# A change to a kernel

A Trainium2 kernel in Tile. Each change is traced through the code before it is run; then its result is given, and at the end why.

## The inputs

From the reference program:

~~~python
D_MODEL = 1024
BATCH = 1
SEQ = 256
DEPTH = 2
DEC_BATCH = 8
DEC_SEQ = 8
PAST_LEN = 2048
PAGE_SIZE = 128
N_POOL_GROUPS = 4
POOL_WINDOWS = (2, 4, 8, 16)
POOL_WIDTH = D_MODEL
POOL_GROUP_DIM = POOL_WIDTH // N_POOL_GROUPS
POOL_BUF = max(POOL_WINDOWS) - 1
CONV_WIDTH = D_MODEL
CONV_KERNEL = 31
CONV_BUF = CONV_KERNEL - 1
N_MEM = 256
XATTN_HEADS = 4
XATTN_HEAD_DIM = D_MODEL // XATTN_HEADS
XATTN_WIDTH = XATTN_HEADS * XATTN_HEAD_DIM
N_BRANCHES = 3
D_FF = 2816
EPS = 1e-6
IN_COLS = POOL_WIDTH + 2 * CONV_WIDTH + XATTN_WIDTH + N_BRANCHES * D_MODEL
kernel_name = "hybrid_pool_conv_xattn_macaron_decoder_step"
_drawn_inputs = setup_inputs
def setup_inputs(seed: int = 0) -> dict:
    key = jax.random.key(seed)
    ks = jax.random.split(key, 32)
    f32 = jnp.float32
    def nrm(k, shape, scale):
        return jax.random.normal(k, shape, f32) * scale
    def gain(k, shape):
        return 1.0 + 0.05 * jax.random.normal(k, shape, f32)
    return {
        "x_prompt": nrm(ks[0], (BATCH, SEQ, D_MODEL), 1.0),
        "x_sample": nrm(ks[1], (DEC_BATCH, DEC_SEQ, D_MODEL), 1.0),
        "mem_prompt": nrm(ks[2], (BATCH, N_MEM, D_MODEL), 1.0),
        "state_pool": nrm(ks[3], (DEPTH, DEC_BATCH, POOL_BUF, POOL_WIDTH), 1.0),
        "state_conv": nrm(ks[4], (DEPTH, DEC_BATCH, CONV_BUF, CONV_WIDTH), 0.5),
        "cache_mem_k": nrm(ks[5], (DEPTH, DEC_BATCH, N_MEM, XATTN_HEADS, XATTN_HEAD_DIM), 1.0),
        "cache_mem_v": nrm(ks[6], (DEPTH, DEC_BATCH, N_MEM, XATTN_HEADS, XATTN_HEAD_DIM), 1.0),
        "ffn1_norm": gain(ks[7], (DEPTH, D_MODEL)),
        "ffn1_w_gu": nrm(ks[8], (DEPTH, D_MODEL, 2 * D_FF), D_MODEL ** -0.5),
        "ffn1_w_down": nrm(ks[9], (DEPTH, D_FF, D_MODEL), D_FF ** -0.5),
        "mix_norm": gain(ks[10], (DEPTH, D_MODEL)),
        "w_in": nrm(ks[11], (DEPTH, D_MODEL, IN_COLS), D_MODEL ** -0.5),
        "mem_norm": gain(ks[12], (DEPTH, D_MODEL)),
        "w_mem_kv": nrm(ks[13], (DEPTH, D_MODEL, 2 * XATTN_WIDTH), D_MODEL ** -0.5),
        "w_pool": nrm(ks[14], (DEPTH, N_POOL_GROUPS, POOL_GROUP_DIM, POOL_GROUP_DIM), POOL_GROUP_DIM ** -0.5),
        "pool_scale": 0.5 + 0.1 * jax.random.normal(ks[15], (DEPTH, POOL_WIDTH), f32),
        "w_dw": nrm(ks[16], (DEPTH, CONV_KERNEL, CONV_WIDTH), CONV_KERNEL ** -0.5),
        "b_dw": nrm(ks[17], (DEPTH, CONV_WIDTH), 0.02),
        "conv_ln_g": gain(ks[18], (DEPTH, CONV_WIDTH)),
        "conv_ln_b": nrm(ks[19], (DEPTH, CONV_WIDTH), 0.02),
        "w_pw": nrm(ks[20], (DEPTH, CONV_WIDTH, D_MODEL), CONV_WIDTH ** -0.5),
        "w_out": nrm(ks[21], (DEPTH, D_MODEL, D_MODEL), D_MODEL ** -0.5),
        "ffn2_norm": gain(ks[22], (DEPTH, D_MODEL)),
        "ffn2_w_gu": nrm(ks[23], (DEPTH, D_MODEL, 2 * D_FF), D_MODEL ** -0.5),
        "ffn2_w_down": nrm(ks[24], (DEPTH, D_FF, D_MODEL), D_FF ** -0.5),
        "final_norm": gain(ks[25], (D_MODEL,)),
    }
def setup_inputs(seed=0):
    import zlib
    import numpy as np
    out = dict(_drawn_inputs(seed))
    spreads = {}
    factors = {'b_dw': 2.994, 'conv_ln_b': 6.845}
    for name, (base, spread) in spreads.items():
        noise = np.random.default_rng([zlib.crc32(name.encode()), seed]).standard_normal(out[name].shape)
        drawn = base * np.exp(spread * noise) if base else spread * noise
        out[name] = __import__('jax').numpy.asarray(drawn.astype(out[name].dtype))
    for name, factor in factors.items():
        out[name] = (out[name] * factor).astype(out[name].dtype)
    return out
~~~

## The kernel

This version passes the check below. Parts that the changes do not touch are left out, as marked.

~~~python
from contextlib import ExitStack
import concourse.bass as bass
import concourse.tile as tile
from concourse import mybir
from concourse._compat import with_exitstack
F32 = mybir.dt.float32
F32R = mybir.dt.float32r
I32 = mybir.dt.int32
AF = mybir.ActivationFunctionType
ALU = mybir.AluOpType
AX = mybir.AxisListType
L = 2
P = 128
KB = 8
TP = 256
TS = 64
T = TP + TS
NJ = 22
NM = 256
POOLW = (2, 4, 8, 16)
CB = 30
PB = 15
TAPS = 31
ZW = CB + T + CB * 8
UW = PB + T + PB * 8
EPS = 1e-6
NRAW = 4
NW = 4
LA = 3
NBIG = 8
C_LEAD = 24
RC = 3.0
RN = 6.0
RS = 2.0
RP = 2
C_G1, C_GM, C_G2, C_GK, C_PS, C_BD, C_LG, C_LB, C_WD = 0, 8, 16, 24, 32, 40, 48, 56, 64
C_LAYER = 64 + TAPS * 8
C_GF = L * C_LAYER
C_CNT = C_GF + 8
C_ID = C_CNT + 64
C_ALL = C_ID + P
LP = (2 * NJ * 24 + 720) // 16
MP = NJ * 24 // 16
def stream_plan():
# ... lines 45 to 47 left out
    for l in range(L):
# ... lines 49 to 56 left out
        for g in range(4):
            nb += 32 + (4 if g else 0)
            at.setdefault((nb + C_LEAD) // 16, []).extend([("k", l, 2 * g), ("k", l, 2 * g + 1)])
        for b in range(1, 8, 2):
            nb += 16 + (4 if b == 1 else 0)
            at.setdefault((nb + C_LEAD) // 16, []).extend([("v", l, b - 1), ("v", l, b)])
        nb += 64 + 64 + 64
# ... lines 64 to 66 left out
    for n, c in enumerate(seq):
        items += at.get(n, [])
        items.append(("w", c))
    return items, seq
@with_exitstack
def trunk_kernel(
    ctx: ExitStack,
    tc: tile.TileContext,
    x_in: bass.AP,
# ... lines 76 to 80 left out
    sc_in: bass.AP,
    c_in: bass.AP,
    y_out: bass.AP,
    po_out: bass.AP,
    co_out: bass.AP,
    mk_out: bass.AP,
    mv_out: bass.AP,
):
    nc = tc.nc
    const = ctx.enter_context(tc.tile_pool(name="const", bufs=1))
    rawp = ctx.enter_context(tc.tile_pool(name="raw", bufs=NRAW))
    wp = ctx.enter_context(tc.tile_pool(name="w", bufs=NW))
    big = ctx.enter_context(tc.tile_pool(name="big", bufs=NBIG))
    tp = ctx.enter_context(tc.tile_pool(name="tmp", bufs=2))
    ps = ctx.enter_context(tc.tile_pool(name="ps", bufs=1, space=bass.MemoryType.PSUM))
    uid = [0]
    clk = {"pe": 0.0, "dve": 0.0, "pool": 0.0}
    class Timed:
        def __init__(self, engine, key, per, fixed):
            self.engine, self.key, self.per, self.fixed = engine, key, per, fixed
        def __getattr__(self, name):
            op = getattr(self.engine, name)
            def issue(*args, **kw):
                out = kw["out"] if "out" in kw else args[0]
                clk[self.key] += (self.fixed + self.per * out.free_size()) * 1e-3
                return op(*args, **kw)
            return issue
    dve = Timed(nc.vector, "dve", 1.04, 70.0)
    pool = Timed(nc.gpsimd, "pool", 2.2, 80.0)
    def nm(s):
        uid[0] += 1
        return f"{s}_{uid[0]}"
    def bigt(shape, dt, s):
        return big.tile([P] + shape, dt, name=nm(s), tag="big")
    def t320(s):
        return tp.tile([P, T], F32, name=nm(s), tag="t320", bufs=7)
    def psum(tag, bufs):
        return ps.tile([P, 512], F32, name=nm(tag), tag=tag, bufs=bufs)
    def pmm():
        return psum("mm", 3)
    wide = [0]
    def pwide():
        wide[0] += 1
        return pmm() if wide[0] % 5 in (1, 2, 3) else psum("cv", 2)
    def pst():
        return psum("st", 2)
    cst = const.tile([P, C_ALL], F32, name="cst")
    x = const.tile([P, KB, T], F32, name="x")
    nc.scalar.dma_start(cst[:, :8], c_in[:, :8])
    onesr = const.tile([P, P], F32R, name="ones")
    pool.memset(onesr[:, :].bitcast(F32), 1.0 / 1024.0)
    ones = onesr[:, :].bitcast(F32)
    ident = cst[:, C_ID:C_ID + P]
    kt = const.tile([P, KB, NM], F32, name="kt")
    rmem = const.tile([P, NM], F32, name="rmem")
    rmcol = const.tile([P, 2], F32, name="rmcol")
    def ccol(l, off, i):
        c = l * C_LAYER + off + i
        return cst[:, c:c + 1]
    items, seq = stream_plan()
    class Stream:
        def __init__(self):
            self.pos = 0
            self.live = 0
            self.raw = {}
            self.units = {}
            self.nsplit = 0
            self.nunits = 2 * len(seq)
            self.blk = 0
            self.tick = -1
            self.share = False
        def issue(self):
            while self.pos < len(items) and self.live < NRAW:
                it = items[self.pos]
                t = rawp.tile([P, 2048], F32, name=nm("raw"), tag="raw")
# ... lines 156 to 175 left out
        def piece(self, *it):
            assert it in self.raw, it
            return self.raw[it]
        def done(self, *it):
            del self.raw[it]
            self.live -= 1
            self.issue()
        def split(self, u):
            c, half = seq[u // 2], u % 2
            raw = self.piece("w", c)[:, half * 1024:half * 1024 + 1024]
            hi = wp.tile([P, 1024], F32R, name=nm("whi"), tag="whi")
            lo = wp.tile([P, 1024], F32R, name=nm("wlo"), tag="wlo")
            if self.share and u % 2 == 0:
                nc.scalar.copy(hi[:, :], raw)
                nc.scalar.mul(lo[:, :], raw, -1.0)
                nc.gpsimd.dma_start(lo[:, :], w_in[c][:, half * 1024:half * 1024 + 1024], accum_op=ALU.add)
            else:
                n = 512 if u == 0 else 1024
                for e in range(0, 1024, n):
                    h, r = hi[:, e:e + n], raw[:, e:e + n]
                    nc.scalar.copy(h, r)
                    dve.tensor_tensor(out=lo[:, e:e + n], in0=r, in1=h.bitcast(F32), op=ALU.subtract)
            self.units[u] = (hi, lo)
            if half == 1:
                self.done("w", c)
        def unit(self, u):
            while self.tick < u:
                self.tick += 1
                run_deferred()
                while self.nsplit < min(self.nunits, self.tick + LA + 1):
                    self.split(self.nsplit)
                    self.nsplit += 1
                pump()
                self.units.pop(self.tick - 2, None)
            return self.units[u]
        def block(self):
            u, i = divmod(self.blk, 8)
            self.blk += 1
            hi, lo = self.unit(u)
            return hi[:, i * P:i * P + P], lo[:, i * P:i * P + P]
    later = []
    def defer(fn, n=1):
        later.append([n, fn])
    def run_deferred():
        ready = []
        for d in later:
            d[0] -= 1
            if d[0] <= 0:
                ready.append(d)
        for d in ready:
            later.remove(d)
            d[1]()
    def flush():
        while later:
            run_deferred()
    side = {}
    def pump():
        clk["dve"] = max(clk["dve"], clk["pe"] - 2.0)
        clk["pool"] = max(clk["pool"], clk["pe"] - 2.0)
        for name in list(side):
            task = side[name]
            task[2] += task[1]
            while task[2] >= 1.0:
                task[2] -= 1.0
                if next(task[0], "end") == "end":
                    side.pop(name, None)
                    break
    def start(name, gen, rate):
        side[name] = [gen, rate, 0.0]
    def drain(name):
        if name in side:
            for _ in side[name][0]:
                pass
            side.pop(name, None)
    ws = Stream()
    def chain(out, xs, n):
        i, last = 0, len(xs) - 1
        while i <= last:
            m = min(8 - ws.blk % 8, last + 1 - i)
            blocks = [(xs[i + e], ws.block()) for e in range(m)]
            for e, ((xh, xl), (hi, lo)) in enumerate(blocks):
                nc.tensor.matmul(out, hi, xh, start=(i + e == 0), stop=False)
                nc.tensor.matmul(out, hi, xl, start=False, stop=False)
            for e, ((xh, xl), (hi, lo)) in enumerate(blocks):
                nc.tensor.matmul(out, lo, xh, start=False, stop=(i + e == last))
            clk["pe"] += 3 * m * (3 + n / 2.4) * 1e-3
            i += m
    def rsqrt_ops(ms, n, out, work=None):
        a, b, c, d = work or [t320("rx")[:, :n] for _ in range(4)]
        v = dve
        v.tensor_scalar(out=a, in0=ms, scalar1=EPS, scalar2=None, op0=ALU.add)
        v.tensor_scalar(out=b.bitcast(I32), in0=a.bitcast(I32), scalar1=-0.5, scalar2=1597463007.0,
                        op0=ALU.mult, op1=ALU.add)
        yield
        v.tensor_tensor(out=c, in0=b, in1=a, op=ALU.mult)
        v.tensor_tensor(out=c, in0=c, in1=b, op=ALU.mult)
        yield
        v.tensor_scalar(out=d, in0=c, scalar1=0.375, scalar2=-1.25, op0=ALU.mult, op1=ALU.add)
        v.tensor_tensor(out=d, in0=d, in1=c, op=ALU.mult)
        v.scalar_tensor_tensor(out=b, in0=d, scalar=1.875, in1=b, op0=ALU.add, op1=ALU.mult)
        yield
        v.tensor_tensor(out=c, in0=b, in1=a, op=ALU.mult)
        v.scalar_tensor_tensor(out=c, in0=c, scalar=-0.5, in1=b, op0=ALU.mult, op1=ALU.mult)
        v.scalar_tensor_tensor(out=out, in0=c, scalar=1.5, in1=b, op0=ALU.add, op1=ALU.mult)
        yield
    def rsqrt_now(ms, n, out):
        for _ in rsqrt_ops(ms, n, out):
            pass
    class Stat:
        def __init__(self):
            self.acc = tp.tile([P, T], F32, name=nm("acc"), tag="acc", bufs=1)
            self.i = 0
        def add(self, src):
            if self.i == 0:
                nc.scalar.activation(self.acc[:, :], src, AF.Square)
            else:
                s = t320("sq")
                nc.scalar.activation(s[:, :], src, AF.Square)
                dve.tensor_tensor(out=self.acc[:, :], in0=self.acc[:, :], in1=s[:, :], op=ALU.add)
            self.i += 1
    def mean_bc(acc, n, tag="st"):
        hi, lo = (tp.tile([P, T], F32R, name=nm(i), tag="t320", bufs=7)[:, :n] for i in ("mh", "ml"))
        split_plain(acc, hi, lo)
        m = psum(tag, 2)
        nc.tensor.matmul(m[:, :n], onesr[:, :], hi, start=True, stop=False)
        nc.tensor.matmul(m[:, :n], onesr[:, :], lo, start=False, stop=True)
        return m[:, :n]
    def split_scaled(xb, g, hi, lo):
        nc.scalar.mul(hi, xb, g)
        dve.scalar_tensor_tensor(out=lo, in0=xb, scalar=g, in1=hi.bitcast(F32), op0=ALU.mult, op1=ALU.subtract)
    def split_plain(src, hi, lo):
        nc.scalar.copy(hi, src)
        dve.tensor_tensor(out=lo, in0=src, in1=hi.bitcast(F32), op=ALU.subtract)
    def new_h():
        return bigt([KB, T], F32R, "hhi"), bigt([KB, T], F32R, "hlo")
    rstd = const.tile([P, T], F32, name="rstd")
    def hx(h):
        return [(h[0][:, k, :], h[1][:, k, :]) for k in range(KB)]
    def ffn(h, mean, on_block, at_down=None):
        xs = hx(h)
        hid = []
        for c in range(3):
            hid.append((bigt([8, T], F32R, "hidh"), bigt([8, T], F32R, "hidl")))
        def ref(j):
            return hid[j // 8][0][:, j % 8, :], hid[j // 8][1][:, j % 8, :]
        def stat():
            rsqrt_now(mean(), T, rstd[:, :])
        defer(stat, 2)
        for j in range(NJ):
            pg = pwide()
            chain(pg[:, :T], xs, T)
            sg = t320("sg")
            def ev_gate(pg=pg, sg=sg):
                dve.tensor_tensor(out=sg[:, :], in0=pg[:, :T], in1=rstd[:, :], op=ALU.mult)
                nc.scalar.activation(sg[:, :], sg[:, :], AF.Silu)
            pu = pwide()
            if j == 0:
                chain(pu[:, :T], xs, T)
                ev_gate()
            else:
                ev_gate()
                chain(pu[:, :T], xs, T)
            up = t320("up")
            dve.tensor_tensor(out=up[:, :], in0=pu[:, :T], in1=rstd[:, :], op=ALU.mult)
            dve.tensor_tensor(out=up[:, :], in0=up[:, :], in1=sg[:, :], op=ALU.mult)
            def fin(j=j, up=up):
                split_plain(up[:, :], *ref(j))
            defer(fin)
        flush()
        refs = [ref(j) for j in range(NJ)]
        if at_down is not None:
            at_down()
        for o in range(KB):
            pd = pwide()
            chain(pd[:, :T], refs, T)
            dve.scalar_tensor_tensor(out=x[:, o, :], in0=pd[:, :T], scalar=0.5, in1=x[:, o, :],
                                           op0=ALU.mult, op1=ALU.add)
            on_block(o)
    def deferred_norm(l, off, squares=True):
        h = new_h()
        st = Stat()
        def on_block(o):
            split_scaled(x[:, o, :], ccol(l, off, o), h[0][:, o, :], h[1][:, o, :])
            if squares:
                st.add(x[:, o, :])
        return h, st, on_block
    def mem_operands(l, box):
        raw = ws.piece("m", l)
        mh = (bigt([KB, NM], F32R, "memh"), bigt([KB, NM], F32R, "meml"))
        box.append(mh)
        if l == 0:
            acc = t320("macc")
        for k in range(KB):
            src = raw[:, k * NM:(k + 1) * NM]
            f = t320("mf")[:, :NM]
            nc.scalar.mul(f, src, ccol(l, C_GK, k))
            nc.scalar.copy(mh[0][:, k, :], f)
            dve.tensor_tensor(out=mh[1][:, k, :], in0=f, in1=mh[0][:, k, :].bitcast(F32), op=ALU.subtract)
            if l == 0:
                if k == 0:
                    nc.scalar.activation(acc[:, :NM], src, AF.Square)
                else:
                    s = t320("sq")
                    nc.scalar.activation(s[:, :NM], src, AF.Square)
                    dve.tensor_tensor(out=acc[:, :NM], in0=acc[:, :NM], in1=s[:, :NM], op=ALU.add)
            yield
        ws.done("m", l)
        if l == 0:
            m = mean_bc(acc[:, :NM], NM)
            yield
            rsqrt_now(m, NM, rmem[:, :])
            m2 = pst()
            for i in range(2):
                nc.tensor.transpose(m2[:, i * P:(i + 1) * P], rmem[:, i * P:(i + 1) * P], ident)
            for i in range(2):
                nc.scalar.copy(rmcol[:, i:i + 1], m2[:, i * P:i * P + 1])
    def kv_keys(l, mh):
        for o in range(KB):
            pk = pwide()
            chain(pk[:, :NM], [(mh[0][:, k, :], mh[1][:, k, :]) for k in range(KB)], NM)
            dve.tensor_tensor(out=kt[:, o, :], in0=pk[:, :NM], in1=rmem[:, :], op=ALU.mult)
        nc.gpsimd.dma_start(mk_out[l], kt[:, :, :])
    def kv_values(l, mh, vt):
        for half in range(2):
            pv = [pmm(), pmm()]
            for kp in range(4):
                assert ws.blk % 8 == 0
                hi, lo = ws.unit(ws.blk // 8)
                ws.blk += 8
                w4 = [(kk, mb) for kk in range(2) for mb in range(2)]
                for kk, mb in w4:
                    k, wh = 2 * kp + kk, hi[:, kk * 512:kk * 512 + 512]
                    nc.tensor.matmul(pv[mb][:, :], mh[0][:, k, mb * P:mb * P + P], wh, start=(k == 0), stop=False)
                    nc.tensor.matmul(pv[mb][:, :], mh[1][:, k, mb * P:mb * P + P], wh, start=False, stop=False)
                for kk, mb in w4:
                    k, wl = 2 * kp + kk, lo[:, kk * 512:kk * 512 + 512]
                    nc.tensor.matmul(pv[mb][:, :], mh[0][:, k, mb * P:mb * P + P], wl, start=False, stop=(k == KB - 1))
                    clk["pe"] += 0.65
            for mb in range(2):
                nc.scalar.mul(vt[:, mb, half * 512:half * 512 + 512], pv[mb][:, :], rmcol[:, mb:mb + 1])
# ... lines 416 to 431 left out
    def conv_sample(l, z, y, zdone, cdone, sdone):
        for j in range(KB):
# ... lines 434 to 436 left out
            pr = tp.tile([P, 1280], F32, name=nm("pr"), tag="pr", bufs=1)
# ... lines 438 to 456 left out
            while j not in cdone:
                yield
            nc.scalar.activation(y[j][:, TP:T], pr[:, 0, :], AF.Identity, bias=ccol(l, C_BD, j))
            sdone.append(j)
    def conv_gen(l, z, zdone, ch, gate):
        ysum = tp.tile([P, T], F32, name=nm("ysum"), tag="ysum", bufs=1)
# ... lines 463 to 467 left out
        while lanes:
            for i, lane in enumerate(list(lanes)):
                if i == 1 and n < TAPS // 2:
                    continue
                if next(lane, "end") == "end":
                    lanes.remove(lane)
                clk["dve"] += 0.06
            n += 1
            yield
        while len(sdone) < KB:
            yield
        dve.tensor_tensor(out=ysum[:, :], in0=y[0], in1=y[1], op=ALU.add)
        for j in range(2, KB):
            dve.tensor_tensor(out=ysum[:, :], in0=ysum[:, :], in1=y[j], op=ALU.add)
        yield
        sc = tp.tile([P, 1280], F32, name=nm("lns"), tag="pr", bufs=1)
        work = [sc[:, i * T:(i + 1) * T] for i in range(4)]
        mu = mean_bc(ysum[:, :], T, "cv")
        for j in range(KB):
            dve.tensor_tensor(out=y[j], in0=y[j], in1=mu, op=ALU.subtract)
            sq = work[0] if j == 0 else work[1 + j % 3]
            nc.scalar.activation(sq, y[j], AF.Square)
            if j > 0:
                dve.tensor_tensor(out=work[0], in0=work[0], in1=sq, op=ALU.add)
            yield
        var = mean_bc(work[0], T, "cv")
        r = tp.tile([P, T], F32, name=nm("lnr"), tag="ysum", bufs=1)
        for _ in rsqrt_ops(var, T, r[:, :], work):
            yield
        while "open" not in gate:
            yield
        side["conv"][1] = RN
        ch.append((bigt([KB, T], F32R, "chi"), bigt([KB, T], F32R, "clo")))
        hi, lo = ch[0]
        for j in range(KB):
            yj = y[j]
# ... lines 504 to 507 left out
            if j > 0:
                dve.tensor_tensor(out=lo[:, j - 1, :], in0=y[j - 1], in1=hi[:, j - 1, :].bitcast(F32),
                                        op=ALU.subtract)
            yield
        dve.tensor_tensor(out=lo[:, KB - 1, :], in0=y[KB - 1], in1=hi[:, KB - 1, :].bitcast(F32),
                                op=ALU.subtract)
    def softmax_rows(sc, n, e, small):
        mx, sm = small
        dve.reduce_max(mx[:, :n], sc, axis=AX.X)
        dve.tensor_scalar(out=mx[:, :n], in0=mx[:, :n], scalar1=-0.0625, scalar2=None, op0=ALU.mult)
        for i in range(n):
            nc.scalar.activation(e[:, i, :], sc[:, i, :], AF.Exp, bias=mx[:, i:i + 1], scale=0.0625,
                                 accum_out=sm[:, i:i + 1])
        yield
        dve.reciprocal(sm[:, :n], sm[:, :n])
        for i in range(n):
            nc.scalar.mul(e[:, i, :], e[:, i, :], sm[:, i:i + 1])
        yield
    def small2():
        return (tp.tile([P, 2], F32, name=nm("mx"), tag="mx", bufs=4),
                tp.tile([P, 2], F32, name=nm("sm"), tag="sm", bufs=4))
    def prompt_scores(q, h):
        sc = pst()
        clk["pe"] += 1.73
        s3 = sc[:, :].rearrange("p (b m) -> p b m", b=2)
        for tb in range(2):
            for e in range(2):
                nc.tensor.matmul(s3[:, tb, :], q[:, 2 * h + e, tb * P:tb * P + P], kt[:, 2 * h + e, :],
                                 start=(e == 0), stop=(e == 1))
        yield
        ex = tp.tile([P, 2, NM], F32, name=nm("ex"), tag="ex", bufs=2)
        yield from softmax_rows(s3, 2, ex, small2())
        yield
        tr = pst()
        for mb in range(2):
            for tb in range(2):
                clk["pe"] += 0.22
                nc.tensor.transpose(tr[:, mb * 256 + tb * P:mb * 256 + tb * P + P], ex[:, tb, mb * P:mb * P + P], ident)
        nc.scalar.copy(kt[:, 2 * h:2 * h + 2, :], tr[:, :].rearrange("p (b t) -> p b t", b=2))
        yield
    def sample_scores(l, qz, sc, b):
        g, bb = divmod(b, 4)
        raw = ws.piece("k", l, b)
        for e in range(2):
            for h in range(4):
                d = 2 * h + e
                nc.tensor.matmul(sc[32 * h:32 * h + 32, :NM], qz[:, g, d * P + 32 * bb:d * P + 32 * bb + 32],
                                 raw[:, d * NM:(d + 1) * NM], start=(bb == 0 and e == 0), stop=(bb == 3 and e == 1),
                                 tile_position=(0, 32 * h))
        clk["pe"] += 1.02
        ws.done("k", l, b)
    def sample_softmax(sc, pp):
        ex = tp.tile([P, 2, NM], F32, name=nm("exs"), tag="ex", bufs=2)
        yield from softmax_rows(sc[:, :NM].rearrange("p (o m) -> p o m", o=1), 1, ex, small2())
        yield
        tr = pst()
        for mb in range(2):
            nc.tensor.transpose(tr[:, mb * P:mb * P + P], ex[:, 0, mb * P:mb * P + P], ident)
        for mb in range(2):
            dst = pp[:, mb * 512:mb * 512 + 544].rearrange("p (b c) -> p b c", b=4)[:, :, :P]
            dst = dst.rearrange("p b (h s) -> p b h s", h=4)[:, :, :, :8]
            nc.scalar.copy(dst, tr[:, mb * P:mb * P + P].rearrange("p (h b t) -> p b h t", h=4, b=4))
        yield
    def sample_values(l, pp, po, b):
        bb = b % 4
        raw = ws.piece("v", l, b)
        for mb in range(2):
            for h in range(4):
                at = mb * 512 + bb * P + 32 * h
                nc.tensor.matmul(po[32 * h:32 * h + 32, :256], pp[:, at:at + 32],
                                 raw[:, mb * 1024 + h * 256:mb * 1024 + h * 256 + 256],
                                 start=(bb == 0 and mb == 0), stop=(bb == 3 and mb == 1), tile_position=(0, 32 * h))
        clk["pe"] += 1.02
        ws.done("v", l, b)
    def sample_out(po, ats, g):
        ex = tp.tile([P, 2, NM], F32, name=nm("exo"), tag="ex", bufs=2)
        nc.scalar.copy(ex[:, 0, :], po[:, :256])
        yield
        tr = pst()
        for e in range(2):
            nc.tensor.transpose(tr[:, e * P:e * P + P], ex[:, 0, e * P:e * P + P], ident)
        for e in range(2):
            dst = ats.rearrange("p (h e) (t b) -> p e h b t", e=2, b=8)[:, e, :, 4 * g:4 * g + 4, :]
            nc.scalar.copy(dst, tr[:, e * P:e * P + P].rearrange("p (h b t) -> p h b t", h=4, b=4))
        yield
    def mixer(l, mh, acc, on_block):
        hn = []
        def norm_gen():
            rsqrt_now(mean_bc(acc[:, :], T), T, rstd[:, :])
            yield
            hn.append(new_h())
            hi, lo = hn[0]
            for k in range(KB):
                hf = t320("hf")
                dve.scalar_tensor_tensor(out=hf[:, :], in0=x[:, k, :], scalar=ccol(l, C_GM, k), in1=rstd[:, :],
                                         op0=ALU.mult, op1=ALU.mult)
                nc.scalar.copy(hi[:, k, :], hf[:, :])
                yield
                dve.tensor_tensor(out=lo[:, k, :], in0=hf[:, :], in1=hi[:, k, :].bitcast(F32), op=ALU.subtract)
                yield
        wide[0] = 0
        defer(lambda: start("norm", norm_gen(), 4), 2)
        kv_keys(l, mh)
        drain("norm")
        xs = hx(hn[0])
        z = [bigt([4, ZW], F32, "z") for _ in range(2)]
        for i in range(2):
            pool.memset(z[i][:, :, 0:CB], 0.0)
            nc.gpsimd.dma_start(z[i][:, :, CB + T:ZW], sc_in[l, :, 4 * i:4 * i + 4, :])
        ch, gate, zdone = [], [], []
        ws.share = True
        for j in range(KB):
            pa = pwide() if j < 2 else pmm()
            chain(pa[:, :T], xs, T)
            pg = pwide() if j < 2 else pmm()
            chain(pg[:, :T], xs, T)
            sg = t320("sgv")
            nc.scalar.activation(sg[:, :], pg[:, :T], AF.Sigmoid)
            def zfin(j=j, pa=pa, sg=sg):
                zj = z[j // 4][:, j % 4, :]
                dve.tensor_tensor(out=zj[:, CB:CB + T], in0=pa[:, :T], in1=sg[:, :], op=ALU.mult)
                nc.gpsimd.dma_start(co_out[l, :, j, :], zj[:, TP:TP + CB + CB * 8])
                zdone.append(j)
                if j == 0:
                    start("conv", conv_gen(l, z, zdone, ch, gate), RC)
            defer(zfin)
        ws.share = False
        va = bigt([2048 + KB * TS], F32, "va")
        vt = va[:, :2048].rearrange("p (b c) -> p b c", b=2)
        sgs = va[:, 2048:].rearrange("p (k t) -> p k t", k=KB)
        kv_values(l, mh, vt)
        flush()
        qa = bigt([KB * TP + KB * TS], F32, "qa")
        q = qa[:, :KB * TP].rearrange("p (k t) -> p k t", k=KB)
        ats = qa[:, KB * TP:].rearrange("p (k t) -> p k t", k=KB)
        qz = bigt([2, 1056], F32, "qz")
        pool.memset(qz[:, :, :], 0.0)
        ws.share = True
        for o in range(KB):
            pq = pmm()
            chain(pq[:, :T], xs, T)
            nc.scalar.copy(q[:, o, :], pq[:, :TP])
            for g in range(2):
                dst = qz[:, g, o * P:o * P + 160].rearrange("p (b c) -> p b c", b=4)[:, :, :8]
                src = pq[:, TP:T].rearrange("p (t b) -> p b t", b=8)[:, 4 * g:4 * g + 4, :]
                nc.scalar.copy(dst, src)
        merged = bigt([KB, T], F32, "merged")
        pps = []
        pls = []
        sc = None
        def pool_maps(g):
            drain("pool")
            pl = pls[g]
            for i in range(2):
                o = 2 * g + i
                pe = pmm()
                chain(pe[:, :T], [(pl[0][:, k, :], pl[1][:, k, :]) for k in range(2)], T)
                dve.scalar_tensor_tensor(out=merged[:, o, :], in0=pe[:, :T], scalar=ccol(l, C_PS, o),
                                         in1=merged[:, o, :], op0=ALU.mult, op1=ALU.mult)
        for g in range(4):
            ut = tp.tile([P, 2, UW], F32, name=nm("ut"), tag="ut", bufs=2)
            pool.memset(ut[:, :, 0:PB], 0.0)
            nc.gpsimd.dma_start(ut[:, :, PB + T:UW], sp_in[l, :, 2 * g:2 * g + 2, :])
            start("att", prompt_scores(q, g), 2)
            for i in range(2):
                pu = pmm()
                chain(pu[:, :T], xs, T)
                nc.scalar.copy(ut[:, i, PB:PB + T], pu[:, :T])
            nc.gpsimd.dma_start(po_out[l, :, 2 * g:2 * g + 2, :], ut[:, :, TP:TP + PB + PB * 8])
            if g:
                pool_maps(g - 1)
            def pool_gen(g=g, ut=ut):
                pl = (tp.tile([P, 2, T], F32R, name=nm("plh"), tag="plh", bufs=1),
                      tp.tile([P, 2, T], F32R, name=nm("pll"), tag="pll", bufs=1))
                pls.append(pl)
                cur = ut
                e0 = PB + TP
                lo, hi, w = 0, UW, 1
                for lev in range(g + 1):
                    nx = tp.tile([P, 2, UW], F32, name=nm("us"), tag="us", bufs=2)
                    lo, hi = lo + w, hi - 8 * w
                    dve.tensor_tensor(out=nx[:, :, lo:e0], in0=cur[:, :, lo:e0], in1=cur[:, :, lo - w:e0 - w],
                                            op=ALU.add)
                    dve.tensor_tensor(out=nx[:, :, e0:hi], in0=cur[:, :, e0:hi],
                                            in1=cur[:, :, e0 + 8 * w:hi + 8 * w], op=ALU.add)
                    w *= 2
                    cur = nx
                    yield
                pf = tp.tile([P, 2, UW], F32, name=nm("us"), tag="us", bufs=2)[:, :, :T]
# ... lines 697 to 706 left out
                                        op=ALU.subtract)
                yield
            start("pool", pool_gen(), RP)
            if g % 2 == 0:
                sc = psum("sa", 1)
            for i in range(2):
                pg = pmm()
                chain(pg[:, :T], xs, T)
                nc.scalar.activation(merged[:, 2 * g + i, :], pg[:, :T], AF.Sigmoid)
            drain("att")
            sample_scores(l, qz, sc, 2 * g)
            sample_scores(l, qz, sc, 2 * g + 1)
            if g % 2 == 1:
                pp = qz[:, g // 2, :]
                pool.memset(pp, 0.0)
                pps.append(pp)
                start("ss", sample_softmax(sc, pp), 1)
        ws.share = False
        po = None
        for o in range(KB):
            pc = pmm()
            chain(pc[:, :T], xs, T)
            s = t320("sgc")
            nc.scalar.activation(s[:, :TP], pc[:, :TP], AF.Sigmoid)
            nc.scalar.activation(sgs[:, o, :], pc[:, TP:T], AF.Sigmoid)
            hd, e = divmod(o, 2)
            pv = pst()
            clk["pe"] += 0.86
            for mb in range(2):
                nc.tensor.matmul(pv[:, :TP], vt[:, mb, o * P:o * P + P], kt[:, 2 * hd + mb, :],
                                 start=(mb == 0), stop=(mb == 1))
            def ev(o=o, s=s, pv=pv):
                dve.tensor_tensor(out=s[:, :TP], in0=pv[:, :TP], in1=s[:, :TP], op=ALU.mult)
                dve.tensor_tensor(out=merged[:, o, :TP], in0=merged[:, o, :TP], in1=s[:, :TP], op=ALU.add)
            defer(ev)
            if o == 1:
                pool_maps(3)
                drain("ss")
            if o % 4 == 0:
                drain("so")
                po = psum("sa", 1)
            if o % 2 == 1:
                sample_values(l, pps[o // 4], po, o - 1)
                sample_values(l, pps[o // 4], po, o)
            if o % 4 == 3:
                start("so", sample_out(po, ats, o // 4), 1)
        sgb = bigt([KB, T], F32, "sgb")
        for o in range(KB):
            pb = pmm()
            chain(pb[:, :T], xs, T)
            nc.scalar.activation(sgb[:, o, :], pb[:, :T], AF.Sigmoid)
            if o == 2:
                drain("so")
                dve.tensor_tensor(out=ats[:, :, :], in0=ats[:, :, :], in1=sgs[:, :, :], op=ALU.mult)
                dve.tensor_tensor(out=merged[:, :, TP:T], in0=merged[:, :, TP:T], in1=ats[:, :, :], op=ALU.add)
                gate.append("open")
        while "conv" in side:
            for name in ("convs", "conv"):
                if name in side and next(side[name][0], "end") == "end":
                    side.pop(name, None)
        chi, clo = ch[0]
        mg = (bigt([KB, T], F32R, "mgh"), bigt([KB, T], F32R, "mgl"))
        cx = [(chi[:, k, :], clo[:, k, :]) for k in range(KB)]
        for o in range(KB):
            pw = pmm()
            chain(pw[:, :T], cx, T)
            dve.tensor_tensor(out=sgb[:, o, :], in0=pw[:, :T], in1=sgb[:, o, :], op=ALU.mult)
            dve.tensor_tensor(out=merged[:, o, :], in0=merged[:, o, :], in1=sgb[:, o, :], op=ALU.add)
            split_plain(merged[:, o, :], mg[0][:, o, :], mg[1][:, o, :])
        mx = hx(mg)
        for o in range(KB):
            pw = pmm()
            chain(pw[:, :T], mx, T)
            dve.tensor_tensor(out=x[:, o, :], in0=pw[:, :T], in1=x[:, o, :], op=ALU.add)
            on_block(o)
    ws.issue()
    h, st, on_block = deferred_norm(0, C_G1, squares=False)
    for o in range(KB):
        if o % 4 == 1:
            ws.split(ws.nsplit)
            ws.nsplit += 1
        on_block(o)
    def first_mean():
        m = pst()
        for o in range(KB):
            s = t320("sq")
            pool.tensor_tensor(out=s[:, :], in0=x[:, o, :], in1=x[:, o, :], op=ALU.mult)
            nc.tensor.matmul(m[:, :T], ones, s[:, :], start=(o == 0), stop=(o == KB - 1))
        return m[:, :T]
    mean = first_mean
    for l in range(L):
        acc, mbox, mem = [], [], []
        def ffn1_block(o, acc=acc):
            if o == 0:
                acc.append(Stat())
            acc[0].add(x[:, o, :])
        ffn(h, mean, ffn1_block, lambda l=l, mem=mem: start("mem", mem_operands(l, mem), 1))
        drain("mem")
        def mix_block(o, l=l, box=mbox):
            if o == 0:
                box.append(deferred_norm(l, C_G2))
            box[0][2](o)
        mixer(l, mem[0], acc[0].acc, mix_block)
        h, st, _ = mbox[0]
        mean = lambda st=st: mean_bc(st.acc[:, :], T)
        if l + 1 < L:
            nxt = []
            def ffn2_block(o, l=l):
                if o == 0:
                    nxt.append(deferred_norm(l + 1, C_G1))
                nxt[0][2](o)
            ffn(h, mean, ffn2_block)
            h, st, _ = nxt[0]
            mean = lambda st=st: mean_bc(st.acc[:, :], T)
        else:
            fst = Stat()
            last = t320("sq")
            def final_block(o):
                if o < KB - 1:
                    fst.add(x[:, o, :])
                else:
                    nc.scalar.activation(last[:, :], x[:, o, :], AF.Square)
                nc.scalar.mul(x[:, o, :], x[:, o, :], cst[:, C_GF + o:C_GF + o + 1])
            ffn(h, mean, final_block)
    m = pst()
    nc.tensor.matmul(m[:, :T], ones, fst.acc[:, :], start=True, stop=False)
    nc.tensor.matmul(m[:, :T], ones, last[:, :], start=False, stop=True)
    rsqrt_now(m[:, :T], T, rstd[:, :])
    for o in (6, 7):
        pool.tensor_tensor(out=x[:, o, :], in0=x[:, o, :], in1=rstd[:, :], op=ALU.mult)
    rb = rstd[:, :].rearrange("p (o t) -> p o t", o=1).to_broadcast([P, 2, T])
    for o in (0, 2, 4):
        dve.tensor_tensor(out=x[:, o:o + 2, :], in0=x[:, o:o + 2, :], in1=rb, op=ALU.mult)
        nc.sync.dma_start(y_out[:, o:o + 2, :], x[:, o:o + 2, :])
    nc.scalar.dma_start(y_out[:, 6:8, :], x[:, 6:8, :])
def _blocks(w):
    k, n = w.shape[0] // P, w.shape[1] // P
    return w.reshape(k, P, n, P).transpose(2, 0, 1, 3)
def _pack_weights(np, a):
    out = []
    def ffn(gu, down):
        b = _blocks(gu)
        out.append(np.stack([b[:NJ], b[NJ:]], axis=1).reshape(-1, P, P))
        out.append(_blocks(down).reshape(-1, P, P))
# ... lines 851 to 875 left out
    xs = a["x_sample"][:, ::-1].transpose(1, 0, 2).reshape(TS, 1024)
# ... lines 877 to 889 left out
    cols.append(np.eye(P, dtype=np.float32))
# ... lines 891 to 896 left out
_OUTS = [("y", (P, KB, T)), ("po", (L, P, KB, PB * 9)), ("co", (L, P, KB, CB * 9)), ("mk", (L, P, KB, NM)),
         ("mv", (L, P, 2, 1024))]
def kernel(**inputs):
# ... lines 900 to 905 left out
    data = _layouts(_np, {n: _np.asarray(v) for n, v in inputs.items()})
    arrays, args = {}, []
    for name in ("x", "mem", "w", "kc", "vc", "sp", "sc", "cst"):
        a = data[name]
        arrays[f"in_{name}"] = a
        args.append(nc.dram_tensor(f"in_{name}", a.shape, _mybir.dt.from_np(a.dtype), kind="ExternalInput").ap())
    for name, shape in _OUTS:
        args.append(nc.dram_tensor(f"out_{name}", shape, _mybir.dt.float32, kind="ExternalOutput").ap())
# ... lines 914 to 916 left out
    y, po, co, mk, mv = (r.results[0][f"out_{n}"] for n, _ in _OUTS)
    c = _np.ascontiguousarray
    def prompt_rows(a):
        return c(a.transpose(0, 3, 2, 1)).reshape(L, 1, -1, 1024)
    def sample_rows(a):
        return c(a.reshape(L, P, KB, -1, 8)[:, :, :, ::-1].transpose(0, 4, 3, 2, 1)).reshape(L, 8, -1, 1024)
# ... lines 923 to 929 left out
~~~

## The check

Each version is built for the chip and then run in the instruction-level simulator with its race detector on. The run must end, and the outputs must be finite and agree with the reference within bounds. A version can fail by a data race, a semaphore race, a deadlock, NaN or inf, wrong values, a read of memory that it has not written, or a refusal by the build. The simulator fills memory that was never written with NaN and refuses most reads of bytes that still belong to an earlier tile. Tile gives a tile its slot at its first write; tiles of one tag take their slots in the order in which the code first writes them, while other ready work may be reordered; a deadlock over slots is found when the kernel is built.

## Change 1, to the kernel above

~~~diff
--- before.py
+++ after.py
@@ -30,6 +30,7 @@
 NBIG = 8
 C_LEAD = 24
 RC = 3.0
+RL = 4
 RN = 6.0
 RS = 2.0
 RP = 2
@@ -87,6 +88,7 @@
     mv_out: bass.AP,
 ):
     nc = tc.nc
+    ctx.enter_context(tc.manual_schedule(engines={mybir.EngineType.PE}))
     const = ctx.enter_context(tc.tile_pool(name="const", bufs=1))
     rawp = ctx.enter_context(tc.tile_pool(name="raw", bufs=NRAW))
     wp = ctx.enter_context(tc.tile_pool(name="w", bufs=NW))
@@ -128,8 +130,8 @@
     x = const.tile([P, KB, T], F32, name="x")
     nc.scalar.dma_start(cst[:, :8], c_in[:, :8])
     onesr = const.tile([P, P], F32R, name="ones")
-    pool.memset(onesr[:, :].bitcast(F32), 1.0 / 1024.0)
     ones = onesr[:, :].bitcast(F32)
+    pool.memset(ones, 1.0 / 1024.0)
     ident = cst[:, C_ID:C_ID + P]
     kt = const.tile([P, KB, NM], F32, name="kt")
     rmem = const.tile([P, NM], F32, name="rmem")
@@ -293,12 +295,14 @@
                 nc.scalar.activation(s[:, :], src, AF.Square)
                 dve.tensor_tensor(out=self.acc[:, :], in0=self.acc[:, :], in1=s[:, :], op=ALU.add)
             self.i += 1
-    def mean_bc(acc, n, tag="st"):
+    def mean_split(acc, n):
         hi, lo = (tp.tile([P, T], F32R, name=nm(i), tag="t320", bufs=7)[:, :n] for i in ("mh", "ml"))
         split_plain(acc, hi, lo)
+        return hi, lo
+    def mean_bc(pair, n, tag="st"):
         m = psum(tag, 2)
-        nc.tensor.matmul(m[:, :n], onesr[:, :], hi, start=True, stop=False)
-        nc.tensor.matmul(m[:, :n], onesr[:, :], lo, start=False, stop=True)
+        nc.tensor.matmul(m[:, :n], onesr[:, :], pair[0], start=True, stop=False)
+        nc.tensor.matmul(m[:, :n], onesr[:, :], pair[1], start=False, stop=True)
         return m[:, :n]
     def split_scaled(xb, g, hi, lo):
         nc.scalar.mul(hi, xb, g)
@@ -318,29 +322,35 @@
             hid.append((bigt([8, T], F32R, "hidh"), bigt([8, T], F32R, "hidl")))
         def ref(j):
             return hid[j // 8][0][:, j % 8, :], hid[j // 8][1][:, j % 8, :]
-        def stat():
-            rsqrt_now(mean(), T, rstd[:, :])
-        defer(stat, 2)
+        def stat(part):
+            defer(lambda: rsqrt_now(part(), T, rstd[:, :]), 2)
+        defer(lambda: stat(mean()))
+        held = []
         for j in range(NJ):
             pg = pwide()
             chain(pg[:, :T], xs, T)
+            if j == 1:
+                for fn in held:
+                    fn()
             sg = t320("sg")
             def ev_gate(pg=pg, sg=sg):
                 dve.tensor_tensor(out=sg[:, :], in0=pg[:, :T], in1=rstd[:, :], op=ALU.mult)
                 nc.scalar.activation(sg[:, :], sg[:, :], AF.Silu)
             pu = pwide()
-            if j == 0:
-                chain(pu[:, :T], xs, T)
+            if j:
                 ev_gate()
             else:
-                ev_gate()
-                chain(pu[:, :T], xs, T)
+                held.append(ev_gate)
+            chain(pu[:, :T], xs, T)
             up = t320("up")
-            dve.tensor_tensor(out=up[:, :], in0=pu[:, :T], in1=rstd[:, :], op=ALU.mult)
-            dve.tensor_tensor(out=up[:, :], in0=up[:, :], in1=sg[:, :], op=ALU.mult)
-            def fin(j=j, up=up):
-                split_plain(up[:, :], *ref(j))
-            defer(fin)
+            def ev_up(pu=pu, up=up, sg=sg, j=j):
+                dve.tensor_tensor(out=up[:, :], in0=pu[:, :T], in1=rstd[:, :], op=ALU.mult)
+                dve.tensor_tensor(out=up[:, :], in0=up[:, :], in1=sg[:, :], op=ALU.mult)
+                defer(lambda: split_plain(up[:, :], *ref(j)))
+            if j:
+                ev_up()
+            else:
+                held.append(ev_up)
         flush()
         refs = [ref(j) for j in range(NJ)]
         if at_down is not None:
@@ -381,9 +391,12 @@
             yield
         ws.done("m", l)
         if l == 0:
-            m = mean_bc(acc[:, :NM], NM)
-            yield
-            rsqrt_now(m, NM, rmem[:, :])
+            pair = mean_split(acc[:, :NM], NM)
+            yield
+            yield
+            rsqrt_now(mean_bc(pair, NM), NM, rmem[:, :])
+            for _ in range(4):
+                yield
             m2 = pst()
             for i in range(2):
                 nc.tensor.transpose(m2[:, i * P:(i + 1) * P], rmem[:, i * P:(i + 1) * P], ident)
@@ -479,10 +492,13 @@
         dve.tensor_tensor(out=ysum[:, :], in0=y[0], in1=y[1], op=ALU.add)
         for j in range(2, KB):
             dve.tensor_tensor(out=ysum[:, :], in0=ysum[:, :], in1=y[j], op=ALU.add)
-        yield
+        side["conv"][1] = RL
+        pair = mean_split(ysum[:, :], T)
+        for _ in range(2 * RL):
+            yield
         sc = tp.tile([P, 1280], F32, name=nm("lns"), tag="pr", bufs=1)
         work = [sc[:, i * T:(i + 1) * T] for i in range(4)]
-        mu = mean_bc(ysum[:, :], T, "cv")
+        mu = mean_bc(pair, T, "cv")
         for j in range(KB):
             dve.tensor_tensor(out=y[j], in0=y[j], in1=mu, op=ALU.subtract)
             sq = work[0] if j == 0 else work[1 + j % 3]
@@ -490,7 +506,10 @@
             if j > 0:
                 dve.tensor_tensor(out=work[0], in0=work[0], in1=sq, op=ALU.add)
             yield
-        var = mean_bc(work[0], T, "cv")
+        pair = mean_split(work[0], T)
+        for _ in range(2 * RL):
+            yield
+        var = mean_bc(pair, T, "cv")
         r = tp.tile([P, T], F32, name=nm("lnr"), tag="ysum", bufs=1)
         for _ in rsqrt_ops(var, T, r[:, :], work):
             yield
@@ -582,7 +601,8 @@
     def sample_out(po, ats, g):
         ex = tp.tile([P, 2, NM], F32, name=nm("exo"), tag="ex", bufs=2)
         nc.scalar.copy(ex[:, 0, :], po[:, :256])
-        yield
+        for _ in range(8):
+            yield
         tr = pst()
         for e in range(2):
             nc.tensor.transpose(tr[:, e * P:e * P + P], ex[:, 0, e * P:e * P + P], ident)
@@ -593,7 +613,7 @@
     def mixer(l, mh, acc, on_block):
         hn = []
         def norm_gen():
-            rsqrt_now(mean_bc(acc[:, :], T), T, rstd[:, :])
+            rsqrt_now(mean_bc(pair[0], T), T, rstd[:, :])
             yield
             hn.append(new_h())
             hi, lo = hn[0]
@@ -606,7 +626,9 @@
                 dve.tensor_tensor(out=lo[:, k, :], in0=hf[:, :], in1=hi[:, k, :].bitcast(F32), op=ALU.subtract)
                 yield
         wide[0] = 0
-        defer(lambda: start("norm", norm_gen(), 4), 2)
+        pair = []
+        defer(lambda: pair.append(mean_split(acc[:, :], T)))
+        defer(lambda: start("norm", norm_gen(), 4), 3)
         kv_keys(l, mh)
         drain("norm")
         xs = hx(hn[0])
@@ -664,11 +686,15 @@
                 chain(pe[:, :T], [(pl[0][:, k, :], pl[1][:, k, :]) for k in range(2)], T)
                 dve.scalar_tensor_tensor(out=merged[:, o, :], in0=pe[:, :T], scalar=ccol(l, C_PS, o),
                                          in1=merged[:, o, :], op0=ALU.mult, op1=ALU.mult)
+        def attend(h):
+            gen = prompt_scores(q, h)
+            next(gen)
+            start("att", gen, 1)
+        attend(0)
         for g in range(4):
             ut = tp.tile([P, 2, UW], F32, name=nm("ut"), tag="ut", bufs=2)
             pool.memset(ut[:, :, 0:PB], 0.0)
             nc.gpsimd.dma_start(ut[:, :, PB + T:UW], sp_in[l, :, 2 * g:2 * g + 2, :])
-            start("att", prompt_scores(q, g), 2)
             for i in range(2):
                 pu = pmm()
                 chain(pu[:, :T], xs, T)
@@ -713,9 +739,12 @@
                 pg = pmm()
                 chain(pg[:, :T], xs, T)
                 nc.scalar.activation(merged[:, 2 * g + i, :], pg[:, :T], AF.Sigmoid)
+            drain("ss")
             drain("att")
             sample_scores(l, qz, sc, 2 * g)
             sample_scores(l, qz, sc, 2 * g + 1)
+            if g < 3:
+                attend(g + 1)
             if g % 2 == 1:
                 pp = qz[:, g // 2, :]
                 pool.memset(pp, 0.0)
@@ -726,28 +755,34 @@
         for o in range(KB):
             pc = pmm()
             chain(pc[:, :T], xs, T)
-            s = t320("sgc")
-            nc.scalar.activation(s[:, :TP], pc[:, :TP], AF.Sigmoid)
+            e = o % 2
+            if e == 0:
+                s2 = tp.tile([P, 2, NM], F32, name=nm("sgc"), tag="ex", bufs=2)
+            nc.scalar.activation(s2[:, e, :], pc[:, :TP], AF.Sigmoid)
             nc.scalar.activation(sgs[:, o, :], pc[:, TP:T], AF.Sigmoid)
-            hd, e = divmod(o, 2)
-            pv = pst()
-            clk["pe"] += 0.86
-            for mb in range(2):
-                nc.tensor.matmul(pv[:, :TP], vt[:, mb, o * P:o * P + P], kt[:, 2 * hd + mb, :],
-                                 start=(mb == 0), stop=(mb == 1))
-            def ev(o=o, s=s, pv=pv):
-                dve.tensor_tensor(out=s[:, :TP], in0=pv[:, :TP], in1=s[:, :TP], op=ALU.mult)
-                dve.tensor_tensor(out=merged[:, o, :TP], in0=merged[:, o, :TP], in1=s[:, :TP], op=ALU.add)
-            defer(ev)
+            if e == 0:
+                continue
             if o == 1:
                 pool_maps(3)
                 drain("ss")
-            if o % 4 == 0:
-                drain("so")
+            drain("so")
+            pv = pst()
+            clk["pe"] += 1.72
+            for i in range(2):
+                for mb in range(2):
+                    c = o - 1 + i
+                    nc.tensor.matmul(pv[:, i * TP:i * TP + TP], vt[:, mb, c * P:c * P + P], kt[:, o - 1 + mb, :],
+                                     start=(mb == 0), stop=(mb == 1))
+            def ev(o=o, s2=s2, pv=pv):
+                m2 = merged[:, o - 1:o + 1, :TP]
+                dve.tensor_tensor(out=s2[:, :, :], in0=pv[:, :].rearrange("p (b t) -> p b t", b=2), in1=s2[:, :, :],
+                                  op=ALU.mult)
+                dve.tensor_tensor(out=m2, in0=m2, in1=s2[:, :, :], op=ALU.add)
+            defer(ev)
+            if o % 4 == 1:
                 po = psum("sa", 1)
-            if o % 2 == 1:
-                sample_values(l, pps[o // 4], po, o - 1)
-                sample_values(l, pps[o // 4], po, o)
+            sample_values(l, pps[o // 4], po, o - 1)
+            sample_values(l, pps[o // 4], po, o)
             if o % 4 == 3:
                 start("so", sample_out(po, ats, o // 4), 1)
         sgb = bigt([KB, T], F32, "sgb")
@@ -788,11 +823,18 @@
         on_block(o)
     def first_mean():
         m = pst()
+        def part():
+            return m[:, :T]
         for o in range(KB):
             s = t320("sq")
             pool.tensor_tensor(out=s[:, :], in0=x[:, o, :], in1=x[:, o, :], op=ALU.mult)
             nc.tensor.matmul(m[:, :T], ones, s[:, :], start=(o == 0), stop=(o == KB - 1))
-        return m[:, :T]
+        return part
+    def later_mean(st):
+        def split():
+            pair = mean_split(st.acc[:, :], T)
+            return lambda: mean_bc(pair, T)
+        return split
     mean = first_mean
     for l in range(L):
         acc, mbox, mem = [], [], []
@@ -808,7 +850,7 @@
             box[0][2](o)
         mixer(l, mem[0], acc[0].acc, mix_block)
         h, st, _ = mbox[0]
-        mean = lambda st=st: mean_bc(st.acc[:, :], T)
+        mean = later_mean(st)
         if l + 1 < L:
             nxt = []
             def ffn2_block(o, l=l):
@@ -817,7 +859,7 @@
                 nxt[0][2](o)
             ffn(h, mean, ffn2_block)
             h, st, _ = nxt[0]
-            mean = lambda st=st: mean_bc(st.acc[:, :], T)
+            mean = later_mean(st)
         else:
             fst = Stat()
             last = t320("sq")
~~~

### Trace

1. The diff, in order.
 - `RL = 4`: a step rate for the side task "conv".
 - `tc.manual_schedule(engines={mybir.EngineType.PE})`: TensorE work keeps code order.
 - `ones`: the same memset through the same bitcast, under a name.
 - `mean_bc` is divided into `mean_split` (two "t320" tiles) and `mean_bc(pair, ...)` (one PSUM tile).
 - `ffn`: the statistics take three ticks; block 0's `ev_gate` and `ev_up` wait in `held`.
 - `mem_operands`, `conv_gen`, `sample_out`: extra yields between producer and matmul.
 - `norm_gen`: a deferred split, then a start at n=3.
 - `attend(h)`: score matmuls issued one group early; a new `drain("ss")`.
 - The value loop: pairs of `o`, an `s2` tile on tag "ex", and a two-half `pv` on tag "st".
 - `first_mean` and `later_mean` return callables.

2. With TensorE in code order, is there a slot cycle? One needs a tile whose first write comes in code before the last access of the tile it must replace, or in the same instruction as that access. Data dependencies point backward in code, so the remaining work is to check each touched tag in code order. The builder's own handling of `manual_schedule` is not printed, so it is taken as meaning what its name says.

3. `ffn`, first trips: is `rstd` written before the held readers? The first `chain` enters a new unit, so `run_deferred` calls `stat(mean())`, which appends `[2, fn]` after `ready` was formed. The `pu` chain of j=0 brings the count to 1. The `pg` chain of j=1 brings it to 0 and runs `rsqrt_now(part(), ...)`, ahead of that chain's matmuls. The held functions are called after the chain. This needs one tick per 8-block chain; the down phase is 8*22=176 blocks, and the pool maps add 16 blocks, both multiples of 8, so each 8-block chain of `ffn` starts on a new unit. Closed by `if j == 1` standing after `chain(pg[:, :T], xs, T)`.

4. Do the held closures bind the right tiles? `ev_gate(pg=pg, sg=sg)` and `ev_up(pu=pu, up=up, sg=sg, j=j)` bind as defaults, and the inner lambda reads `ev_up`'s own parameters. PSUM: pg0, pu0 and pg1 are live together before any reader. Three consecutive `pwide` calls take at most 3 of "mm" and 2 of "cv", so they fit. pu1 is first written after both held functions have read pg0 and pu0. A middle trip, j=10, reads pg before the pu chain, as formerly. The last, j=21, leaves its split to `flush()`, which precedes `at_down` and the down chains.

5. Tag "t320", 7 buffers: can a pair that stays live over ticks exhaust it? In `ffn` the pair plus four "rx" tiles make 6, and no `sg` or `up` is written before the held calls. In `mem_operands`, `macc` is read by the split, then the pair waits two yields beside one "sq" from `ffn1_block`. In `conv_gen` the pair waits 8 yields, two ticks at rate 4; the gate tiles that used "t320" in the value loop are now on "ex". The lines of `conv_lane` are left out, but the lanes have ended before that split. No write waits on a later reader.

6. PSUM "cv" in `conv_gen`: `mu` is read through eight subtractions, `var` in the first step of `rsqrt_ops`; that is two tiles for two buffers. The mixer's `pwide` calls for j<2 are evacuated earlier. Tag "ysum" has one buffer: `r` replaces `ysum`, whose last read is inside `mean_split`. Is `side["conv"]` present when its rate is set? The generator only runs out of `side`, and both `pump` and the closing loop pop it after "end", so the key exists.

7. `norm_gen` uses `pair[0]`: at kv_keys tick 1 the append runs; at tick 3 `start("norm", ...)` runs, then that tick's `pump` takes the first step. kv_keys gives 8 ticks, and `drain("norm")` finishes. Tag "acc" (one buffer) is next written in `mix_block`, long after the split. `later_mean(st)` takes `st` as a parameter, so later rebinding does not reach it.

8. `attend`: attend(0) reads `q[:, 0:2]` and `kt[:, 0:2, :]`, all written before. The call `next(gen)` ends at the first yield after the score matmuls. attend(g+1) comes after `drain("att")`; group g's probabilities were copied into `kt[:, 2g:2g+2]`, while group g+1 reads rows 2g+2 and 2g+3, still keys. g=3 starts nothing, and g=3's own task is drained in that trip.

9. Tag "st", two buffers, at g=1: `sc` of attend(2) is written, then "ss" starts. In `pump` "att" stands before "ss", so its softmax reads `sc` before "ss" takes its `tr`. Every `tr` is copied in the same step. Tag "sa", one buffer: at g=2 the new `sc` is first written in `sample_scores`; could "ss" still need the old one? The added `drain("ss")` stands before it and closes this.

10. Tag "ex", two buffers, in the value loop. Here `blk % 8` is 4 (12 pool blocks done), so o=0 ticks once mid-chain and "ss" writes `exs`; then s2(0) takes the other slot. At o=1 `drain("ss")` transposes `exs`. At o=2 the tick first runs `ev` of o=1, which reads s2(0), then s2(2) is written into a free slot. At o=4 the tick runs `ev` of o=3, then `pump` writes `exo`; s2(4) follows into the second slot. At o=5 `drain("so")` finishes `exo`, and s2(6) at o=6 finds it free. After o=7, the first tick of the `sgb` loop runs the last `ev` and then writes the second `exo`. No cycle appears.

11. `po` and `pv`: `po` is made at o=1 and o=5, after `drain("ss")` and `drain("so")` respectively, so the single "sa" bank's old reader is earlier in code. `pv` is 2*256 fp32 = 2048 bytes, one bank. Its two groups run one after the other; the second `start` clears bits over the bank, which by the Trainium skill's PSUM page does not change the first half's data, and the first group is already complete. Indices: c=o-1 and c=o share head (o-1)/2, so `kt[:, o - 1 + mb, :]` equals the former `2 * hd + mb`. At o=1 `pool_maps(3)` precedes every `ev`, so `merged` is complete before the sum.

12. Operand legality in `ev`: one PSUM input as [128,2,256], one SBUF input of the same shape, SBUF output. The same skill page allows VectorE one PSUM tensor input. `s2[:, e, :]` is 256 wide, equal to TP, and both halves are written before the read.

13. `sample_out` with eight yields: group 0 is drained at o=5, group 1 by `drain("so")` at o==2 of the `sgb` loop, before `ats` is read and the gate opens. The order of raw pieces is unchanged: k pieces after the `pg` chains, v pieces at odd `o`. The layout of `stream_plan` is partly left out, but no weight block moved.

14. Weighing: the riskiest new accesses are block 0's held read of `rstd` and the sharing of tag "ex". The first is closed by the three-tick count of step 3, the second by `run_deferred()` standing before `pump()` in `unit` and by the drains. Nothing found fails; what stays open is how the builder treats in-order TensorE. The forecast is a pass.

Verdict before the run: it passes the check (chance of passing: 88 in 100).

### Result

The version passed the check.

## Why change 1 passed

A near version read memory that it had not written, or went out of bounds:

~~~text
RuntimeError: Attempt to read data for sbuf tensor rstd_83 (id: 12) accessed memory that's uninitialized
~~~

From that version to this one:

~~~diff
--- before.py
+++ after.py
@@ -326,7 +326,11 @@
             defer(lambda: rsqrt_now(part(), T, rstd[:, :]), 2)
         defer(lambda: stat(mean()))
+        held = []
         for j in range(NJ):
             pg = pwide()
             chain(pg[:, :T], xs, T)
+            if j == 1:
+                for fn in held:
+                    fn()
             sg = t320("sg")
             def ev_gate(pg=pg, sg=sg):
@@ -334,16 +338,18 @@
                 nc.scalar.activation(sg[:, :], sg[:, :], AF.Silu)
             pu = pwide()
-            if j == 0:
-                chain(pu[:, :T], xs, T)
+            if j:
                 ev_gate()
             else:
-                ev_gate()
-                chain(pu[:, :T], xs, T)
+                held.append(ev_gate)
+            chain(pu[:, :T], xs, T)
             up = t320("up")
-            dve.tensor_tensor(out=up[:, :], in0=pu[:, :T], in1=rstd[:, :], op=ALU.mult)
-            dve.tensor_tensor(out=up[:, :], in0=up[:, :], in1=sg[:, :], op=ALU.mult)
-            def fin(j=j, up=up):
-                split_plain(up[:, :], *ref(j))
-            defer(fin)
+            def ev_up(pu=pu, up=up, sg=sg, j=j):
+                dve.tensor_tensor(out=up[:, :], in0=pu[:, :T], in1=rstd[:, :], op=ALU.mult)
+                dve.tensor_tensor(out=up[:, :], in0=up[:, :], in1=sg[:, :], op=ALU.mult)
+                defer(lambda: split_plain(up[:, :], *ref(j)))
+            if j:
+                ev_up()
+            else:
+                held.append(ev_up)
         flush()
         refs = [ref(j) for j in range(NJ)]
~~~

The risk was block 0 of `ffn` reading `rstd` too early. The change lengthens the statistics: the first tick runs `stat(mean())`, which calls `defer` again with count 2. The pu chain of j=0 lowers that to 1. The pg chain of j=1 lowers it to 0 and runs `rsqrt_now`, which writes `rstd`. Each full chain of 8 blocks gives one tick.

The near version already had that delay but kept `chain(pu[:, :T], xs, T)` then `ev_gate()` at j=0. That read comes in code before the pg chain of j=1. In the first `ffn` nothing had yet written `rstd`, and the simulator said `rstd_83` "accessed memory that's uninitialized". The message names the tensor that was read; the code shows that its first write comes later.

The passing version appends `ev_gate` and `ev_up` to `held` and calls them under `if j == 1`, after that pg chain. In the kernel before the change, `defer(stat, 2)` ran within the pu chain of j=0, ahead of its `ev_gate()`. In a later `ffn` the near version's early read would find the earlier contents of `rstd` (not run).

Rule, from the code and the message: a read must follow in code the write that fills the tile.

On a chip. No chip run of this version is shown, and a pass in the simulator leaves that open.

The trace in hindsight. Step 3 decided it: the near version has the same three-tick count, but its block 0 reads `rstd` before the third tick. Recounted: three ticks before `rstd`; 176 down blocks and 16 pool blocks, both multiples of 8; 12 pool blocks before the value loop, so `blk % 8` is 4; a pair plus four "rx" tiles is 6 of 7; `pv` is 2048 bytes. The pass settles that the builder accepts this kernel with `manual_schedule` and finds no slot deadlock. Step 2 rested on a guess about `manual_schedule`; step 5 touched `conv_lane`, which is left out, and step 13 `stream_plan`, which is partly left out. What the pass shows of PSUM and slot use holds for the simulator.

To carry over. When a deferred computation gains a stage, count the ticks to its write by hand for the first trip, and check that every first-trip reader of that tile is issued after the tick that writes it.
